# A change to a kernel

A Trainium2 kernel in Tile. Each change is traced through the code before it is run; then its result is given, and at the end why.

## The inputs

From the reference program:

~~~python
D_MODEL = 1024
BATCH = 1
SEQ = 512
DEPTH = 1
DEC_BATCH = 8
DEC_SEQ = 1
PAST_LEN = 4096
PAGE_SIZE = 128
CONV_W = 4
D_RNN = 1280
RG_BLOCK = 128
RG_BLOCKS = D_RNN // RG_BLOCK
RG_C = 8.0
GDN_HEADS = 8
GDN_DK = 128
GDN_DV = 128
GDN_KW = GDN_HEADS * GDN_DK
GDN_VW = GDN_HEADS * GDN_DV
GDN_CONV_C = 2 * GDN_KW + GDN_VW
GDN_CHUNK = 64
MLA_HEADS = 8
Q_LORA = 384
KV_LORA = 256
QK_NOPE = 64
QK_ROPE = 32
V_HEAD = 128
MLA_VW = MLA_HEADS * V_HEAD
MLA_SCALE = (QK_NOPE + QK_ROPE) ** -0.5
ROPE_BASE = 10000.0
Q_BLOCK = 128
D_FF = ((8 * D_MODEL // 3 + 255) // 256) * 256
N_BRANCH = 3
IN_SIZES = (D_RNN, D_RNN, GDN_CONV_C, GDN_VW, GDN_HEADS, GDN_HEADS, Q_LORA, KV_LORA + QK_ROPE, N_BRANCH * D_MODEL)
N_IN = sum(IN_SIZES)
EPS = 1e-6
kernel_name = 'hybrid_rglru_gdn_mla_adaln_step'
~~~

The reference program's inputs, by name, type and shape:

~~~text
x_prompt: float32 [1, 512, 1024]
x_sample: float32 [8, 1, 1024]
cache_ckv: float32 [1, 320, 128, 256]
cache_krope: float32 [1, 320, 128, 32]
state_rg_conv: float32 [1, 8, 3, 1280]
state_rg_h: float32 [1, 8, 1280]
state_gdn_conv: float32 [1, 8, 3, 3072]
state_gdn_S: float32 [1, 8, 8, 128, 128]
page_table: int32 [8, 32]
c_prompt: float32 [1, 1024]
c_sample: float32 [8, 1024]
w_ada: float32 [1, 1024, 6144]
b_ada: float32 [1, 6144]
g_norm1: float32 [1, 1024]
g_norm2: float32 [1, 1024]
w_in: float32 [1, 1024, 10416]
rg_conv_w: float32 [1, 4, 1280]
rg_conv_b: float32 [1, 1280]
rg_wa: float32 [1, 10, 128, 128]
rg_ba: float32 [1, 1280]
rg_wx: float32 [1, 10, 128, 128]
rg_bx: float32 [1, 1280]
rg_lambda: float32 [1, 1280]
gdn_conv_w: float32 [1, 4, 3072]
gdn_A_log: float32 [1, 8]
gdn_dt_bias: float32 [1, 8]
gdn_norm_g: float32 [1, 128]
mla_q_norm_g: float32 [1, 384]
w_uq: float32 [1, 384, 768]
mla_kv_norm_g: float32 [1, 256]
w_ukv: float32 [1, 256, 1536]
w_rg_proj: float32 [1, 1280, 1024]
w_gdn_proj: float32 [1, 1024, 1024]
w_mla_proj: float32 [1, 1024, 1024]
w_o: float32 [1, 1024, 1024]
w_ffn_in: float32 [1, 1024, 5632]
w_ffn_out: float32 [1, 2816, 1024]
g_final: float32 [1024]
~~~

## The kernel

This version passes the check below. Parts that the changes do not touch are left out, as marked.

~~~python
from contextlib import ExitStack, nullcontext
from itertools import chain, islice, product
import numpy as np
import concourse.bass as bass
import concourse.tile as tile
from concourse import mybir
F32 = mybir.dt.float32
F32R = mybir.dt.float32r
BF16 = mybir.dt.bfloat16
I32 = mybir.dt.int32
AF = mybir.ActivationFunctionType
ALU = mybir.AluOpType
# ... lines 13 to 19 left out
NT = 2 * HB
CW = 544
EPS = 1e-6
H = 8
SCALE = float(96 ** -0.5)
# ... lines 25 to 29 left out
for _name, _w in (("gn1", 8), ("gn2", 8), ("gf", 8), ("bada", 48), ("rgw", 40), ("rgb", 10), ("rba", 10),
                  ("rbx", 10), ("lam", 10), ("gw", 96), ("alog", 8), ("dtb", 8), ("gng", 1), ("qng", 3),
                  ("kng", 2), ("h0", 80), ("cT", 72)):
    _PRM[_name] = (_n, _w)
    _n += _w
NPRM = _n
_CST = {}
_n = 0
for _name, _w in (("ident", 128), ("ones", 128), ("neg", 128), ("css", 2),
                  ("eps", 4), ("eye8", 64), ("selkr", 128), ("sele", 128), ("selo", 128), ("mj", 4),
                  ("s9", 9), ("h16", 2), ("rep", 128), ("nlo", 2), ("s8", 8)):
# ... lines 41 to 48 stand in the diff
VBUF = 5
DL = 8
GL = 5
FILL = (4, 4, 3, 1, 3)
def view2(t):
    return t.rearrange("p (a b) -> p a b", a=2)
def pr(t):
    return view2(t)[:, :, 0:256]
def sm(t):
# ... lines 58 to 64 left out
def build(tc, I, O):
    with ExitStack() as es:
        emit(es, tc, I, O)
def emit(es, tc, I, O):
    nc = tc.nc
    V, A, G, TE, SP = nc.vector, nc.scalar, nc.gpsimd, nc.tensor, nc.sync
    def pool(name, **kw):
        return tc.tile_pool(name=name, bufs=1, reuse_waits="tile", **kw)
    cp = es.enter_context(tc.tile_pool(name="cst", bufs=1))
    wp = es.enter_context(tc.tile_pool(name="wp", bufs=2))
    dr = es.enter_context(tc.tile_pool(name="dr", bufs=1, space=DRAM))
    cst = cp.tile([128, NCST], F32, name="cst")
    prm = cp.tile([128, NPRM], F32, name="prm")
    SP.dma_start(prm, I["prm"])
    def C(n):
        a, w = _CST[n]
        return cst[:, a:a + w]
    def Pm(n):
        a, w = _PRM[n]
        return prm[:, a:a + w]
    ident, ones = C("ident"), C("ones")
    e1 = C("eps")[:, 0:1]
    e2 = C("eps")[:, 1:2]
    zero1 = C("eps")[:, 3:4]
# ... lines 89 to 94 left out
    def s_tile(tag="s"):
        return bank.get(tag, bank["pool"]).tile([128, 512], F32, tag=tag, name=tag, bufs=bank["bufs"][tag])
    def P2(t):
        return t[:, :, 0:HB]
    queue = [SP]
    def load(src, n, p=wp, bufs=2):
        raw = p.tile([128, 1024], F32, tag="raw", name="raw", bufs=bufs)
        queue[0].dma_start(raw[:, :n], src)
        return raw
    def split(raw, n, p=wp, bufs=2):
        hi = p.tile([128, 1024], F32R, tag="whi", name="whi", bufs=bufs)
        lo = p.tile([128, 1024], F32R, tag="wlo", name="wlo", bufs=bufs)
        A.activation(hi[:, :n], raw[:, :n], AF.Copy)
# ... lines 108 to 111 left out
    def gemm(pt, ws, xs, nk, k0=0, start=True, stop=True, halves=((0, 1),), ks=None):
# ... lines 113 to 119 left out
    def hilo(p, src, tag, bufs=None):
# ... lines 121 to 123 left out
        A.activation(hi, src, AF.Copy)
        V.tensor_tensor(lo, src, hi, ALU.subtract)
        return hi, lo
    mod = cp.tile([128, 48, 9], F32, name="mod")
    sc = cp.tile([128, 8, 32], F32, name="sc")
    ab1 = cp.tile([128, 8, 9], F32, name="ab1")
    ab2 = cp.tile([128, 8, 9], F32, name="ab2")
    cT = Pm("cT").rearrange("p (k n) -> p k n", k=8)
    G.memset(sc, 0.0)
    A.activation(ab1, cT, AF.Tanh, scale=0.5)
    V.scalar_tensor_tensor(sc[:, :, 0:9], ab1, 1.0, cT, ALU.add, ALU.mult)
    V.tensor_scalar(sc[:, :, 0:9], sc[:, :, 0:9], 0.5, None, ALU.mult)
    def ada_a(i, p, bufs):
        wa = [p.tile([128, 1024], F32, tag="wa", name="wa", bufs=bufs) for _ in range(2)]
        for r in range(2):
            SP.dma_start(wa[r], I["w_ada"][i, r])
        pt = s_tile()
        for r in range(2):
            w = wa[r].rearrange("p (t n) -> p t n", t=4)
            for j in range(4):
                TE.matmul(pt[32 * j:32 * j + 32, 0:256], sc[:, 4 * r + j, :], w[:, j, :], start=r == 0, stop=r == 1)
        md = p.tile([128, 256], F32, tag="md", name="md", bufs=2)
        A.activation(md, pt[:, 0:256], AF.Copy)
        return md
    def ada_b(i, md):
        p2 = s_tile()
# ... lines 150 to 157 stand in the diff
        for i, c in enumerate((0, 128, 132)):
            TE.matmul(pt[:, i:i + 1], ss[:, o + c:o + c + 128], ones[:, 0:1], start=True, stop=True)
        r = p.tile([128, 2, 3], F32, tag="r3", name="r3", bufs=2)
        A.activation(r[:, 0], pt[:, 0:3], AF.Sqrt, scale=1.0 / n, bias=e1)
        V.reciprocal(r[:, 1], r[:, 0])
        for i, (c, w) in enumerate(((0, 128), (128, 128), (256, 4))):
            TE.matmul(rs[:, c:c + w], r[:, 1, i:i + 1].to_broadcast([128, 128]), ident[:, 128 - w:128],
                      start=True, stop=True)
        return rs[:, 0:HB]
    def sum_squares(p, tiles, tag, bufs, w=NT):
# ... lines 168 to 175 left out
    def rstd(p, n, ss, tag, bufs, w=NT, tiles=None):
        rs = p.tile([128, w], F32, tag=tag, name="rs", bufs=bufs)[:, 0:NT]
        for a in range(2):
            A.activation(rs[:, a * HB:(a + 1) * HB], rstd_half(ss, n, a, p, tiles and tiles()), AF.Copy)
        return rs
    def modulate(p, xt, rs, ab, sh, hi, lo, k):
# ... lines 182 to 184 left out
        A.activation(pr(hf), pr(xn), AF.Identity, scale=ab[:, k, 0:1], bias=sh[:, k, 0:1])
# ... lines 186 to 188 left out
        A.activation(hi, hf, AF.Copy)
# ... lines 190 to 192 left out
    Qst = cp.tile([96, 3, 8, 32], F32, name="Qst")
# ... lines 194 to 197 left out
    V.tensor_scalar(gng, Pm("gng"), 0.5, None, ALU.mult)
    osf = cp.tile([128, 8, 8], F32, name="osf")
    omS = cp.tile([128, 8, 8], F32, name="omS")
    G.memset(Qst, 0.0)
    d_cq = dr.tile([3, 128, NT], F32, name="d_cq")
# ... lines 203 to 207 left out
    with ExitStack() as pha:
# ... lines 209 to 211 left out
        with ExitStack() as sub:
# ... lines 213 to 215 left out
            for k in range(8):
                SP.dma_start(xt[k], I["xT"][k])
            SP.dma_start(cst, I["cst"])
# ... lines 219 to 223 left out
            for k in range(8 + 2):
                if k < 8:
                    mds[k] = ada_a(k, p0, 12)
                if 1 <= k < 9:
                    ada_b(k - 1, mds.pop(k - 1))
# ... lines 229 to 268 left out
        with ExitStack() as sub:
            pa = sub.enter_context(pool("pa"))
            psum(sub, "psa", mm=2, s=2, c=2)
            def tg_tile(name):
                return pa.tile([128, CW], F32, tag="tg", name=name, bufs=4)
            def cw_tile(name):
                return pa.tile([128, CW], F32, tag="cw", name=name, bufs=6)
# ... lines 276 to 297 left out
            SP.dma_start(ct[64:128, 0:NT], I["csk"])
            pt = win_gemm(0)
            kr = tg_tile("kr")
            A.activation(view2(kr[:, 0:NT])[0:64], P2(pt)[0:64], AF.Copy)
            V.tensor_tensor(view2(kr[:, 0:NT])[64:128], P2(pt)[64:128], view2(ct[:, 0:NT])[64:128], ALU.mult)
            ab = pa.tile([64, 8], F32, name="ab")
            V.tensor_copy(ab.rearrange("p (a b) -> p a b", a=2), sm(kr[:, 0:NT])[0:64])
            pt = s_tile()
            for c in range(4):
                TE.transpose(pt[:, c * 64:(c + 1) * 64], kr[0:64, off(c):off(c) + 128], ident[0:64, 0:64])
            TE.transpose(pt[0:8, 256:320], ab, ident[0:64, 0:64])
            ptv = pt[:, 0:320].rearrange("p (c u h) -> p c u h", c=5, u=2)[:, :, :, 0:8]
            sx = pa.tile([128, 4, 50], F32, name="sx")
            bx = pa.tile([128, 5, 8], F32, name="bx")
            G.memset(sx[:, 3], 0.0)
            G.memset(bx[:, 4], 0.0)
            x5 = sx[:, 3, 0:40].rearrange("p (c h) -> p c h", c=5)
            dtb = Pm("dtb").unsqueeze(1)
            V.tensor_tensor(x5[:, 0:4], ptv[:, 0:4, 0], dtb.to_broadcast([128, 4, 8]), ALU.add)
            V.tensor_tensor(x5[0:8, 4], ptv[0:8, 4, 0], Pm("dtb")[0:8], ALU.add)
            A.activation(bx[:, 0:4], ptv[:, 0:4, 1], AF.Tanh, scale=0.5)
            A.activation(bx[0:8, 4], ptv[0:8, 4, 1], AF.Tanh, scale=0.5)
            V.tensor_scalar(gb[:, :, 1], bx[:, 0:4], 0.5, 0.5, ALU.mult, ALU.add)
            V.tensor_scalar(egS[:, 1], bx[0:8, 4], -0.5, -0.5, ALU.mult, ALU.add)
            V.tensor_scalar(sx[:, 3, 40:50], Pm("lam"), -1.0, None, ALU.mult)
            sp = softplus(sx[:, 3], [sx[:, i] for i in range(3)])
            V.tensor_scalar(lc[:, 0], sp[:, 40:50], -4.0, None, ALU.mult)
            V.tensor_scalar(lc[:, 1], sp[:, 40:50], 2.0, None, ALU.mult)
            nea = pa.tile([128, 8], F32, name="nea")
            A.activation(nea, Pm("alog"), AF.Exp)
            gx = sx[:, 0, 0:40].rearrange("p (c h) -> p c h", c=5)
            V.scalar_tensor_tensor(gx, sp[:, 0:40].rearrange("p (c h) -> p c h", c=5), -1.0,
                                   nea.unsqueeze(1).to_broadcast([128, 5, 8]), ALU.mult, ALU.mult)
            A.activation(egS[:, 0], gx[0:8, 4], AF.Exp)
            tri = pa.tile([128, 128], F32, tag="jk", name="tri", bufs=2)
            V.tensor_scalar(tri, C("neg"), -1.0, None, ALU.is_ge)
            pt = s_tile()
# ... lines 335 to 338 left out
            pt = s_tile()
            for c in range(4):
                TE.transpose(pt[0:8, c * 128:(c + 1) * 128], gb[:, c, 0, :], ident)
            A.activation(R, pt[0:8, :], AF.Copy)
            d_R = dr.tile([8, 512], F32, name="d_R")
            SP.dma_start(d_R, R)
            def rotary_key():
                pk = mm_tile()
                for a in range(2):
                    TE.matmul(pk[:, a, 0:HB], C("selkr")[64:128, :], kr[64:128, a * HB:(a + 1) * HB], start=True, stop=True)
                kf = tg_tile("kf")[:, 0:NT]
                A.activation(view2(kf), P2(pk), AF.Copy)
                SP.dma_start(O["krope"], kf[0:32, :])
                SP.dma_start(d_kr.rearrange("p (a b) -> p a b", a=2), pr(kf))
                V.tensor_copy(kns[64:96, 2].rearrange("p (a b) -> p a b", a=2), sm(kf)[64:96])
            def latent(lo, n, gname, dst, small, out):
                um = []
                for i in range(n):
                    pt = win_gemm(lo + i)
                    u = cw_tile("um")[:, 0:NT]
                    A.activation(view2(u), P2(pt), AF.Copy)
                    um.append(u)
                rs = rstd(pa, 128 * n, sum_squares(pa, um, "tg", 4, CW), "tg", 4, CW)
                for i in range(n):
                    V.scalar_tensor_tensor(um[i], um[i], Pm(gname)[:, i:i + 1], rs, ALU.mult, ALU.mult)
                    SP.dma_start(dst[i], um[i])
                    if out is not None:
                        SP.dma_start(out[i], um[i])
# ... lines 367 to 399 stand in the diff
                                     d_ck.rearrange("c p n -> (c p) n")[96 * t:96 * t + n, a * HB + 256:a * HB + 260])
            gst = pa.tile([128, 24, 35], F32, name="gst")
            nbg = pa.tile([128, 24, 27], F32, name="nbg")
            SP.dma_start(gst, I["st_gdn"])
            def b4(t):
                return t.rearrange("p (c i) -> p c i", c=4)
            gw = Pm("gw").rearrange("p (n j) -> p n j", j=4)
            def rsqrt4(x, name):
                y = pa.tile([128, 2, 4], F32, tag="rsq", name=name, bufs=4)
# ... lines 409 to 411 left out
                for _ in range(4):
# ... lines 413 to 416 left out
            def g_tile(tag, bufs):
                return pa.tile([128, 512], F32, tag=tag, name=tag, bufs=bufs)
            def sm_tile(tag, n, bufs):
                return pa.tile([128, n], F32, tag=tag, name=tag, bufs=bufs)
            def prepare(p):
                hs, qkv = [], []
                Np = pa.tile([128, 8, 128], F32, tag="Np", name="Np", bufs=2)
                for u in range(2):
                    hd = 2 * p + u
                    qk = pa.tile([128, 2, CW], F32, tag="qk", name="qk", bufs=4)
                    vf = pa.tile([128, CW], F32, tag="vf", name="vf", bufs=2)
                    pg = g_tile("pg", 2)
                    SP.dma_start(pg, d_R[hd:hd + 1].to_broadcast([128, 512]))
                    qkv.append((qk, vf, pg))
                    for w in (1, 2, 0):
                        n = 3 * hd + w
                        pt = win_gemm(6 + n)
                        y = conv(pa, pt, gst[:, n], gw[:, n], zero1, nbg[:, n], cw_tile("cy"))
                        th = cw_tile("th")
                        A.activation(th, y, AF.Tanh, scale=0.5)
                        dst = vf if w == 2 else qk[:, w]
                        V.scalar_tensor_tensor(dst, th, 1.0, y, ALU.add, ALU.mult)
                        G.tensor_copy(G3[:, w, hd, :], dst[:, 0:32:4])
                for u, (qk, vf, pg) in enumerate(qkv):
                    hd = 2 * p + u
                    E = g_tile("E", 1)
                    for c in range(4):
                        V.scalar_tensor_tensor(E[:, c * 128:(c + 1) * 128], pg[:, c * 128:(c + 1) * 128],
                                               gb[:, c, 0, hd:hd + 1], C("neg"), ALU.subtract, ALU.add)
                    A.activation(E, E, AF.Exp)
                    gl = pa.tile([128, 2, 4], F32, tag="gl", name="gl", bufs=4)
                    V.tensor_copy(gl[:, 0], pg[:, 127:512:128])
                    V.tensor_tensor(gl[:, 1], gl[:, 0], gb[:, :, 0, hd], ALU.subtract)
                    A.activation(gl, gl, AF.Exp)
                    st = pa.tile([128, 4, 4], F32, tag="st", name="st", bufs=4)
                    jk = sm_tile("jk", 128, 2)
                    pq = s_tile()
                    for c in range(4):
                        TE.transpose(pq[:, c * 128:(c + 1) * 128], qk[:, 0, 32 + c * 128:160 + c * 128], ident)
                    for c in range(4):
                        A.activation(jk, pq[:, c * 128:(c + 1) * 128], AF.Square, accum_out=st[:, 0, c:c + 1])
                    ptk, ptv = s_tile(), s_tile()
                    for c in range(4):
                        TE.transpose(ptk[:, c * 128:(c + 1) * 128], qk[:, 1, 32 + c * 128:160 + c * 128], ident)
                    for c in range(4):
                        TE.transpose(ptv[:, c * 128:(c + 1) * 128], vf[:, 32 + c * 128:160 + c * 128], ident)
# ... lines 463 to 468 left out
                    V.tensor_tensor(st[:, 3], st[:, 3], gb[:, :, 1, hd], ALU.mult)
                    kdec, vs, At = g_tile("kdec", 4), g_tile("vs", 4), g_tile("At", 4)
                    V.tensor_tensor(b4(kdec), b4(ptk), gl[:, 1].unsqueeze(2).to_broadcast([128, 4, 128]), ALU.mult)
# ... lines 472 to 493 left out
            def c_tile(tag, n):
                return pa.tile([128, 8, n], F32, tag=tag, name=tag, bufs=1)
# ... lines 496 to 522 left out
            def double(p, N, Z6):
# ... lines 524 to 532 left out
                pb = s_tile("c")
# ... lines 534 to 550 left out
                for q in (0, 64):
                    a, b = slice(q, q + 32), slice(q + 32, q + 64)
                    pb = s_tile("c")
# ... lines 554 to 564 left out
                a, b = slice(0, 64), slice(64, 128)
                B2 = pa.tile([128, 8, 64], F32, tag="B2", name="B2", bufs=1)
                pb = s_tile("c")
                for c in range(8):
                    TE.matmul(pb[b, c * 64:(c + 1) * 64], N[a, c, b], Y64[:, c], start=True, stop=True)
                A.activation(B2[b], pb[b, 0:512].rearrange("p (c j) -> p c j", c=8), AF.Copy)
                pz = s_tile("c")
# ... lines 572 to 575 left out
            def chunks(p, Z, hs):
                S, os_ = [None, None], [g_tile("o", 2) for _ in range(2)]
                for c in range(4):
                    sl = slice(c * 128, (c + 1) * 128)
                    fl = slice(32 + c * 128, 160 + c * 128)
                    pu = [s_tile("c") for _ in range(2)]
# ... lines 582 to 588 left out
                    for u in range(2):
                        TE.matmul(pu[u][:, 128:256], Z[:, 4 * u + c], rhs[u], start=True, stop=True)
                        x = sm_tile("U", 128, 3)
                        V.tensor_scalar(x, pu[u][:, 128:256], hs[u][1][:, 3, c:c + 1], None, ALU.mult)
                        U.append(x)
                    for u in range(2):
# ... lines 595 to 600 left out
                        Sn.append(x)
                    for u in range(2):
                        po = s_tile()
                        if c:
                            TE.matmul(po[:, 0:128], hs[u][0][:, 0, fl], S[u], start=True, stop=True)
                            x = sm_tile("os", 128, 2)
                            A.activation(x, po[:, 0:128], AF.Copy, scale=eg[:, 0, c, 2 * p + u:2 * p + u + 1])
                        TE.matmul(po[:, 128:256], hs[u][5][:, sl], U[u], start=True, stop=True)
                        if c:
                            V.tensor_tensor(os_[u][:, sl], x, po[:, 128:256], ALU.add)
                        else:
                            A.activation(os_[u][:, sl], po[:, 128:256], AF.Copy)
                    S = Sn
                for u in range(2):
                    o, st = os_[u], hs[u][1]
                    SP.dma_start(O["gS_p"][:, 2 * p + u, :], S[u])
                    sr = pa.tile([128, 4], F32, tag="sr", name="sr", bufs=2)
# ... lines 618 to 623 left out
                    for c in range(4):
                        A.activation(o[:, c * 128:(c + 1) * 128], o[:, c * 128:(c + 1) * 128], AF.Copy, scale=ro[:, c:c + 1])
                return os_
            def zgate(hd, o):
                pt = win_gemm(30 + hd)
                tz = tg_tile("tz")[:, 0:NT]
                A.activation(view2(tz), P2(pt), AF.Tanh, scale=0.5)
                V.scalar_tensor_tensor(view2(tz), view2(tz), 1.0, P2(pt), ALU.add, ALU.mult)
                G.tensor_copy(zz_s[:, hd, :].rearrange("p (a b) -> p a b", a=2), sm(tz))
                pt = s_tile()
                for c in range(4):
                    TE.transpose(pt[:, c * 128:(c + 1) * 128], o[:, c * 128:(c + 1) * 128], ident)
                V.scalar_tensor_tensor(pr(tz), view2(pt), gng, pr(tz), ALU.mult, ALU.mult)
                SP.dma_start(d_og[hd].rearrange("p (a b) -> p a b", a=2), pr(tz))
# ... lines 638 to 644 stand in the diff
            fill(FILL[4])
            for p in range(4):
                Z = double(p, Np, Z6)
                os_ = chunks(p, Z, hs)
                if p < 3:
                    Np, hs = prepare(p + 1)
                    Z6 = diagonal(p + 1, Np)
# ... lines 652 to 658 stand in the diff
                    sample_queries(cqs)
                fill(FILL[p])
            SP.dma_start(O["gconv"], nbg)
        def lru_steps(p):
            def tg_tile(name):
                return p.tile([128, CW], F32, tag="tg", name=name, bufs=4)
            def cw_tile(name):
                return p.tile([128, CW], F32, tag="cw", name=name, bufs=6)
            rst = p.tile([128, 10, 35], F32, name="rst")
            nbr = p.tile([128, 10, 27], F32, name="nbr")
            A.dma_start(rst, I["st_rg"])
            hout = p.tile([128, 10, 9], F32, name="hout")
            rw4 = Pm("rgw").rearrange("p (n j) -> p n j", j=4)
            hb = p.tile([128, 2, 10], F32, name="hb")
            V.tensor_scalar(hb[:, 0], Pm("rba"), 0.5, None, ALU.mult)
            V.tensor_scalar(hb[:, 1], Pm("rbx"), 0.5, None, ALU.mult)
            h0 = Pm("h0").rearrange("p (n s) -> p n s", n=10)
            lru_x, lru_h = {}, {}
            def lru_a(n):
                pt = win_gemm(38 + n)
                xc = conv(p, pt, rst[:, n], rw4[:, n], Pm("rgb")[:, n:n + 1], nbr[:, n],
                          p.tile([128, CW], F32, tag="xc", name="xc", bufs=2))
                rgr = p.tile([128, 256], F32, tag="rgr", name="rgr", bufs=1)
                SP.dma_start(rgr, I["w_rg2"][n])
                lru_x[n] = xc, hilo(p, rgr, "rgw", bufs=1), hilo(p, xc, "xc", bufs=2)
            def lru_b(n):
                xc, (wh, wl), (xh, xl) = lru_x.pop(n)
                tt = []
                for w in range(2):
                    sl = slice(w * 128, w * 128 + 128)
                    t_ = cw_tile(f"t{w}")
                    for a in range(2):
                        ca = slice(a * 272, (a + 1) * 272)
                        pw = s_tile()
                        for i, (a_, b_) in enumerate(((wh, xh), (wh, xl), (wl, xh))):
                            TE.matmul(pw[:, 0:272], a_[:, sl], b_[:, ca], start=i == 0, stop=i == 2)
                        A.activation(t_[:, ca], pw[:, 0:272], AF.Tanh, scale=0.5, bias=hb[:, w, n:n + 1])
                    tt.append(t_)
                tr, ti = tt
                ex, th = cw_tile("ex"), cw_tile("th")
# ... lines 699 to 707 left out
                V.tensor_tensor_scan(hs[:, 32:CW], th[:, 32:CW], ti[:, 32:CW], 0.0, ALU.mult, ALU.add)
# ... lines 709 to 711 left out
                G.tensor_copy(hout[:, n, 0:1], hs[:, CW - 1:CW])
                lru_h[n] = hs
            def lru_c(n):
# ... lines 715 to 724 left out
                SP.dma_start(d_ro[n], ge)
            lru_a(0)
            yield
            for n in range(10):
                if n < 9:
                    lru_a(n + 1)
                    yield
# ... lines 732 to 736 left out
        def delta_samples(pz):
# ... lines 738 to 765 left out
            for t in range(2):
# ... lines 767 to 776 left out
                for j in range(4):
                    hd = 4 * t + j
# ... lines 779 to 783 left out
                for j in range(4):
                    hd = 4 * t + j
# ... lines 786 to 814 left out
                for a in range(2):
# ... lines 816 to 818 left out
                    for j in range(4):
                        hd = 4 * t + j
# ... lines 821 to 843 left out
        pb = smp.enter_context(pool("pb", side="right"))
        pss = smp.enter_context(tc.tile_pool(name="pss", bufs=1, space=PSUM, side="right", reuse_waits="tile"))
        def a_tile(tag):
            return pss.tile([128, 512], F32, tag=tag, name=tag)
# ... lines 848 to 860 left out
        def sample_part(g, part, st, opt):
            SC = pb.tile([128, 1024], F32, tag="SC", name="SC", bufs=2)
            mx = pb.tile([128, 8], F32, tag="mx", name="mx", bufs=2)
            for blk in range(4):
# ... lines 865 to 878 left out
                po = a_tile("sp")
                for t in range(3):
                    for j in range(4):
                        TE.matmul(po[32 * j:32 * j + 32, 0:256], Qst[:, t, 4 * g + j, :], cts[j][:, :, t, :],
                                  start=t == 0, stop=t == 2)
                V.reduce_max(mx[:, blk:blk + 1], po[:, 0:256], axis=AX.X)
                A.activation(SC[:, blk * 256:(blk + 1) * 256], po[:, 0:256], AF.Copy)
                yield
# ... lines 887 to 890 left out
            pa = a_tile("sa")
            for tg in range(4):
                if tg % 2 == 0:
                    vts = []
                    for j in range(4):
                        vt = pb.tile([128, 1024], F32, tag="cv", name="cv", bufs=VBUF)
                        G.indirect_dma_start(vt, None, I["ckv2"], bass.IndirectOffsetOnAxis(
                            ap=vix[:, (4 * g + j) * 4 + part, tg // 2:tg // 2 + 1], axis=0))
                        vts.append(vt)
                ptp = a_tile("sp")
                for t in range(2):
                    TE.transpose(ptp[:, t * 128:(t + 1) * 128], SCv[:, tg * 2 + t], ident)
                PTt = pb.tile([128, 256], F32, tag="PT", name="PT", bufs=2)
                A.activation(PTt, ptp[:, 0:256], AF.Copy)
                for t in range(2):
                    o = (tg % 2 * 2 + t) * 256
                    for j in range(4):
                        TE.matmul(pa[32 * j:32 * j + 32, 0:256], PTt[:, t * 128 + 32 * j:t * 128 + 32 * j + 32],
                                  vts[j][:, o:o + 256], start=tg == 0 and t == 0, stop=tg == 3 and t == 1)
                if tg < 3:
                    yield
            A.activation(opt[:, part], pa[:, 0:256], AF.Copy)
            yield
        def sample_group(g):
            st = pb.tile([128, 4, 8], F32, tag="stt", name="st", bufs=2)
            opt = pb.tile([128, 5, 256], F32, tag="opt", name="opt")
            for part in range(4):
                yield from sample_part(g, part, st, opt)
            uv = [pb.tile([128, 1024], F32, tag="cv", name="uv", bufs=VBUF) for _ in range(2)]
            for c in range(2):
                SP.dma_start(uv[c], I["w_uv"][c])
            pn = a_tile("sa")
            for t in range(3):
                for j in range(4):
                    TE.matmul(pn[32 * j:32 * j + 32, 0:4], Qst[:, t, 4 * g + j, :], kns[:, t, 4 * g:4 * g + 4],
                              start=t == 0, stop=t == 2)
            n4 = pb.tile([128, 4], F32, tag="n4", name="n4", bufs=2)
            V.tensor_tensor(n4, pn[:, 0:4], C("mj"), ALU.mult)
            V.reduce_sum(st[:, 0, 4:5], n4, axis=AX.X)
            G.memset(st[:, 1, 4:5], 1.0)
            pbk = a_tile("sp")
            cb = pb.tile([128, 2, 128], F32, tag="PT", name="cb", bufs=2)
            for c in range(2):
                V.tensor_copy(cb[:, c].rearrange("p (j n) -> p j n", j=4),
                              ckv_s[:, c, 4 * g:4 * g + 4].unsqueeze(2).to_broadcast([128, 4, 32]))
                TE.matmul(pbk[:, c * 128:(c + 1) * 128], cb[:, c], ident, start=True, stop=True)
            A.activation(opt[:, 4], pbk[:, 0:256], AF.Copy)
# ... lines 938 to 942 left out
            V.reciprocal(st[:, 3, 3:4], st[:, 3, 2:3])
            V.tensor_scalar(st[:, 2, 0:5], st[:, 2, 0:5], st[:, 3, 3:4], None, ALU.mult)
            ol = opt[:, 0]
            V.tensor_scalar(ol, ol, st[:, 2, 0:1], None, ALU.mult)
            for i in range(1, 5):
                V.scalar_tensor_tensor(ol, opt[:, i], st[:, 2, i:i + 1], ol, ALU.mult, ALU.add)
            yield
            pt = a_tile("sp")
# ... lines 951 to 965 stand in the diff
            due[0] += n
            for _ in islice(samples, int(due[0])):
                pass
            due[0] -= int(due[0])
        with ExitStack() as sub:
            psum(sub, "psz", mm=2, s=2)
            pz = sub.enter_context(pool("pz"))
            dl = delta_samples(pz)
            for i, _ in enumerate(lru_steps(pz)):
                if i >= DL:
                    for _ in islice(dl, 1):
                        pass
                steps(STEPS[3])
                if i % GL == GL - 1:
                    for d in islice(gates, 1):
                        gate(d, pz.tile([128, CW], F32, tag="tg", name="gt", bufs=4)[:, 0:NT])
            for _ in dl:
                pass
            for d in gates:
                gate(d, pz.tile([128, CW], F32, tag="tg", name="gt", bufs=4)[:, 0:NT])
                steps(STEPS[0])
    d_om = dr.tile([8, 128, 512], F32, name="d_om")
    with ExitStack() as sub:
# ... lines 989 to 992 left out
        def values(lat):
            uvs = [wload(I["w_uv"][c], 1024) for c in range(2)]
            for b in range(4):
# ... lines 996 to 1002 left out
                A.activation(view2(vv[:, b]), pt, AF.Copy)
# ... lines 1004 to 1013 left out
        with ExitStack() as sub2:
            pl = sub2.enter_context(pool("pl"))
            psum(sub2, "psl", mm=2, s=1)
            csq = pl.tile([128, 2, 512], F32, name="csq")
            krp = pl.tile([128, 512], F32, name="krp")
            lat = {}
            for nm, src, n in (("ck", d_ck, 2), ("cq", d_cq, 3)):
                for i in range(n):
                    f = pl.tile([128, NT], F32, tag="bf", name="bf", bufs=2)
                    SP.dma_start(f, src[i])
                    lat[nm, i] = hilo(pl, f, f"{nm}{i}", bufs=1)
            SP.dma_start(csq, I["csq"])
            SP.dma_start(krp, d_kr)
            V.tensor_copy(mbf[:, 0], ident)
            pt = s_tile()
            TE.transpose(pt[:, 0:128], C("neg"), ident)
            V.tensor_copy(mbf[:, 1], pt[:, 0:128])
            values(lat)
            for p in range(4):
                pt = lat_gemm(lat, wload(I["w_uk"][p], 256), 0, "ck", 2)
                kt = ph.tile([128, 2, 512], F32, name=f"kt{p}")
                for u in range(2):
                    lo_, hi_ = slice(64 * u, 64 * u + 64), slice(64 - 64 * u, 128 - 64 * u)
                    A.activation(view2(kt[lo_, u]), pt[lo_, :, 0:256], AF.Copy)
# ... lines 1038 to 1046 left out
        pp = sub.enter_context(pool("pp"))
# ... lines 1048 to 1064 left out
        def attend(p, b, Ps, po):
            n = 128 * (b + 1)
            for u in range(2):
                hd = 2 * p + u
                pT = s_tile("h")
                for kb in range(b + 1):
                    TE.transpose(pT[:, kb * 128:(kb + 1) * 128], Ps[u][:, kb * 128:(kb + 1) * 128], ident)
                PTt = pp.tile([128, 512], F32, tag="PTm", name="PTm", bufs=3)
                A.activation(PTt[:, 0:n], pT[:, 0:n], AF.Copy)
                for kb in range(b + 1):
                    TE.matmul(po[u][:, b * 128:n], vv[:, kb, hd * 128:(hd + 1) * 128], PTt[:, kb * 128:(kb + 1) * 128],
# ... lines 1076 to 1078 left out
        for i, (p, b) in enumerate(order):
            if b == 0:
                po = [s_tile("ho") for _ in range(2)]
            nxt = scores(*order[i + 1]) if i < 15 else None
            attend(p, b, Ps, po)
            Ps = nxt
            steps(STEPS[1])
            if b == 3:
                for u in range(2):
                    om = pp.tile([128, 512], F32, tag="om", name="om", bufs=2)
                    V.tensor_copy(om, po[u])
                    SP.dma_start(d_om[2 * p + u], om)
# ... lines 1091 to 1093 left out
    with ExitStack() as sub:
        pg = sub.enter_context(pool("pg"))
        def fetch(src, n, samples):
            xh, xl = [], []
            for k in range(n):
# ... lines 1099 to 1101 left out
                else:
                    queue[0].dma_start(pr(f), src[k].rearrange("p (a b) -> p a b", a=2))
                    G.tensor_copy(sm(f), samples[:, k, :].rearrange("p (a b) -> p a b", a=2))
                a_, b_ = hilo(pg, f, "br", bufs=18)
                xh.append(a_)
                xl.append(b_)
            return xh, xl
        def merge(xs, nk, w, gate0, first, then=None):
            for d in range(8):
# ... lines 1111 to 1113 left out
                pp = mm_tile()
                n0 = nk if nk <= 8 else nk // 2
                for k0 in range(0, nk, n0):
                    ws = wload(I[w][d, :, k0 * 128:(k0 + n0) * 128], n0 * 128)
                    gemm(pp, ws, xs, n0, k0=k0, start=k0 == 0, stop=k0 + n0 == nk)
                if first:
                    V.scalar_tensor_tensor(view2(macc[d]), view2(tg), 1.0, P2(pp), ALU.add, ALU.mult)
                else:
                    V.scalar_tensor_tensor(view2(tg), view2(tg), 1.0, P2(pp), ALU.add, ALU.mult)
# ... lines 1123 to 1126 left out
        merge(fetch(d_og, 8, osf), 8, "w_gdn", 8, False)
        steps(99)
        smp.close()
        queue[0] = SP
        pw = es.enter_context(pool("pw", side="right"))
        pw_sub = ExitStack()
        wm = pw_sub.enter_context(pool("wm", side="right"))
        mhl = []
        psw = es.enter_context(tc.tile_pool(name="psw", bufs=1, space=PSUM, side="right", reuse_waits="tile"))
# ... lines 1136 to 1147 stand in the diff
    x1 = [x1a[:, k] for k in range(8)]
    for k in range(2):
        A.dma_start(x1[k], I["xT"][k])
    gt = fp.tile([128, 2, 8, 9], F32, name="gt")
    ss = fp.tile([128, NT], F32, name="ss")
    sqt = fp.tile([128, 4], F32, name="sqt")
    def residual(d, i, pt, a=None, square=True):
        if d == 0:
            V.tensor_scalar(gt[:, i], mod[:, 16 + 24 * i:24 + 24 * i], 0.5, None, ALU.mult)
        sl = slice(0, 2) if a is None else slice(a, a + 1)
# ... lines 1158 to 1165 left out
                A.activation(sqt[:, 0:1], ss[:, 0:1], AF.Sqrt)
            if d:
                V.tensor_tensor(view2(ss)[:, sl], view2(ss)[:, sl], view2(sq)[:, sl], ALU.add)
    h2h = [fp.tile([128, NT], F32R, name=f"h2h{k}") for k in range(8)]
    h2l = [fp.tile([128, NT], F32R, name=f"h2l{k}") for k in range(8)]
    with pool("wo") as wo:
        mh, ml = zip(*mhl)
        for d in range(7):
            if d < 6:
# ... lines 1175 to 1189 stand in the diff
                                   Pm("gn2")[:, k:k + 1].to_broadcast([128, 9]), ALU.add, ALU.mult)
            modulate(wo, x1[k], rs, ab2, mod[:, 24:32], h2h[k], h2l[k], k)
    pw_sub.close()
    with pool("f2") as f2:
        for half in range(2):
            fh, fl = [], []
            for f in range(11):
                n = half * 11 + f
                ada(1)
                pg = mm_tile()
                gemm(pg, wload(I["w_f1"][n], 1024), (h2h, h2l), 8)
                pu = mm_tile()
                gemm(pu, wload(I["w_f1"][22 + n], 1024), (h2h, h2l), 8)
# ... lines 1203 to 1207 left out
                fh.append(a_)
                fl.append(b_)
            for d in range(8):
                ws = [(wload(I["w_f2"][d, :, (half * 11 + k0) * 128:(half * 11 + k0 + nk) * 128], nk * 128), k0, nk)
                      for k0, nk in ((0, 6), (6, 5))]
                if half == 0 or d < 7:
# ... lines 1214 to 1217 left out
                    if half:
                        A.activation(x1[d], x1[d], AF.Copy, scale=Pm("gf")[:, d:d + 1])
                    continue
                rs = []
                for a in range(2):
                    sl = slice(a * HB, (a + 1) * HB)
# ... lines 1224 to 1227 left out
                    A.activation(x1[7][:, sl], x1[7][:, sl], AF.Copy, scale=Pm("gf")[:, 7:8])
                    rf = f2.tile([128, HB], F32, tag="rf", name="rf", bufs=2)
                    A.activation(rf, rstd_half(ss, D, a, f2), AF.Copy)
                    rs.append(rf)
                for a in range(2):
                    sl = slice(a * HB, (a + 1) * HB)
                    for k in range(8):
                        e = G if k in (1, 4, 6) else V
                        e.tensor_tensor(x1[k][:, sl], x1[k][:, sl], rs[a], ALU.mult)
                        if k % 2:
                            SP.dma_start(O["y"][k - 1:k + 1, :, sl].rearrange("k p n -> p k n"), x1a[:, k - 1:k + 1, sl])
# ... lines 1239 to 1243 left out
def tiles(W, cols):
    K = W.shape[0]
    return W[:, cols].reshape(K // 128, 128, len(cols)).transpose(1, 0, 2).reshape(128, -1)
def consts():
    c = np.zeros((128, NCST), np.float32)
    def put(n, v):
        a, w = _CST[n]
        c[:, a:a + w] = np.asarray(v).reshape(128, w)
    p = np.arange(128)[:, None]
    q = np.arange(128)[None, :]
    put("ident", p == q)
# ... lines 1255 to 1257 left out
    css = np.full((128, 2), SCALE, np.float32)
    css[64:128, 0] = np.concatenate([cos, sin])[:, 0] * np.float32(SCALE)
    css[0:64, 1] = css[64:128, 0]
    put("css", css)
    put("eps", np.tile(np.array([EPS, 4 * EPS, 512 * EPS * EPS, 0.0]), (128, 1)))
    put("eye8", np.tile(np.eye(8).reshape(1, 64), (128, 1)))
# ... lines 1264 to 1266 left out
    put("sele", s)
    put("selo", np.roll(s, 64, 0))
# ... lines 1269 to 1281 left out
def prep(x):
    x = {k: np.asarray(v) for k, v in x.items()}
    r = {}
    r["xT"] = h260(x["x_prompt"][0], x["x_sample"][:, 0]).T.reshape(8, 128, NT)
    prm = np.zeros((128, NPRM), np.float32)
    def put(n, v):
        a, w = _PRM[n]
        v = np.asarray(v)
        prm[:v.shape[0], a:a + w] = v.reshape(v.shape[0], w)
    def fm(v, n):
        return v.reshape(n, 128).T
# ... lines 1293 to 1295 left out
    put("bada", fm(x["b_ada"][0], 48))
    put("rgw", x["rg_conv_w"][0].reshape(4, 10, 128).transpose(2, 1, 0))
    for a, b in (("rgb", "rg_conv_b"), ("rba", "rg_ba"), ("rbx", "rg_bx"), ("lam", "rg_lambda")):
        put(a, fm(x[b][0], 10))
    put("gw", x["gdn_conv_w"][0].reshape(4, 3, 8, 128).transpose(3, 2, 1, 0))
    put("alog", np.tile(x["gdn_A_log"], (128, 1)))
    put("dtb", np.tile(x["gdn_dt_bias"], (128, 1)))
    put("gng", x["gdn_norm_g"][0][:, None])
    put("qng", fm(x["mla_q_norm_g"][0], 3))
    put("kng", fm(x["mla_kv_norm_g"][0], 2))
    put("h0", x["state_rg_h"][0].reshape(8, 10, 128).transpose(2, 1, 0))
    put("cT", np.concatenate([x["c_prompt"], x["c_sample"]]).reshape(9, 8, 128).transpose(2, 1, 0))
    r["prm"] = prm
    r["cst"] = consts()
# ... lines 1310 to 1315 stand in the diff
    tabs = np.repeat(np.concatenate([coss, sins]), 8, 1)
    r["csk"] = h260(tab.T, tabs.T).T
    csq = np.full((2, 128, 512), SCALE, np.float32)
    csq[0, 64:128] = tab * np.float32(SCALE)
    csq[1, 0:64] = tab * np.float32(SCALE)
    r["csq"] = csq.transpose(1, 0, 2).reshape(128, 1024)
    W = x["w_in"][0]
    Wz = np.concatenate([W, np.zeros((D, 1), np.float32)], 1)
    zc = W.shape[1]
# ... lines 1325 to 1328 left out
    def rng(a, n):
        for i in range(n):
            ch.append(tiles(W, a + i * 128 + np.arange(128)))
    rng(O_MQ, 3)
    rng(O_MKV, 2)
    for hd in range(8):
        for w in range(3):
            rng(O_QKV + w * 1024 + hd * 128, 1)
# ... lines 1337 to 1341 left out
    U = x["w_uq"][0]
    uq = []
    for hd in range(8):
        nope = hd * 96 + np.arange(64)
        ro = hd * 96 + 64 + np.arange(32)
        cols = [nope, ro, np.roll(ro, -16)] if hd % 2 == 0 else [ro, np.roll(ro, -16), nope]
        uq.append(tiles(U, np.concatenate(cols)))
    r["w_uq"] = np.stack([np.concatenate(uq[2 * i:2 * i + 2], 1) for i in range(4)])
    UK = x["w_ukv"][0].reshape(256, 8, 192)
    uk, uv = UK[:, :, :64], UK[:, :, 64:]
    r["w_ukT"] = uk.transpose(1, 2, 0).reshape(4, 128, 256).transpose(1, 0, 2).reshape(128, 1024)
    r["w_uk"] = np.stack([tiles(uk.reshape(256, 512), i * 128 + np.arange(128)) for i in range(4)])
    r["w_uv"] = uv.reshape(2, 128, 1024)
    sg = x["state_gdn_conv"][0].reshape(8, 3, 3, 8, 128).transpose(4, 3, 2, 0, 1).reshape(128, 24, 8, 3)
    for n, (nc_, src) in {"st_gdn": (24, sg),
                          "st_rg": (10, x["state_rg_conv"][0].reshape(8, 3, 10, 128).transpose(3, 2, 0, 1))}.items():
# ... lines 1358 to 1361 left out
    r["S0"] = x["state_gdn_S"][0].reshape(2, 4, 8, 128, 128).transpose(2, 0, 3, 1, 4).reshape(8, 2, 128, 512)
# ... lines 1363 to 1373 left out
    r["ckvT"] = kk.reshape(NPOOL, 128, 3, 96).transpose(0, 3, 2, 1).reshape(NPOOL * 96, 384)
    r["ckv2"] = ck.reshape(NPOOL * 32, 1024)
    pt = x["page_table"].astype(np.int32)
    r["pt"] = pt.reshape(1, 256)
    r["ptk"] = np.tile(pt.reshape(1, 256), (128, 1))
    r["ptv"] = np.repeat(pt.reshape(8, 4, 8).transpose(2, 0, 1).reshape(8, 32), 16, 0)
# ... lines 1380 to 1402 left out
def kernel(**inputs):
# ... lines 1404 to 1407 left out
    I = {n: nc.dram_tensor(f"in_{n}", a.shape, mybir.dt.from_np(a.dtype), kind="ExternalInput").ap()
# ... lines 1409 to 1414 left out
~~~

## The check

Each version is built for the chip and then run in the instruction-level simulator with its race detector on. The run must end, and the outputs must be finite and agree with the reference within bounds. A version can fail by a data race, a semaphore race, a deadlock, NaN or inf, wrong values, a read of memory that it has not written, or a refusal by the build. The simulator fills memory that was never written with NaN and refuses most reads of bytes that still belong to an earlier tile. Tile gives a tile its slot at its first write; tiles of one tag take their slots in the order in which the code first writes them, while other ready work may be reordered; a deadlock over slots is found when the kernel is built.

## Change 1, to the kernel above

~~~diff
--- before.py
+++ after.py
@@ -41,8 +41,7 @@
     _CST[_name] = (_n, _w)
     _n += _w
 NCST = _n
-ADA = ([(k, 8 + k) for k in range(8)] + [(k, k + 1) for k in range(16, 24, 2)] +
-       [(24 + k, 32 + k) for k in range(8)] + [(k, k + 1) for k in range(40, 48, 2)])
+ADA = [(k, 8 + k) for k in range(8)]
 EARLY = 3
 STEPS = (1, 1, 2, 1)
 POOLED = (1, 3, 5)
@@ -150,8 +149,27 @@
         for u, n in enumerate(ADA[i]):
             TE.matmul(p2[:, u * 16:u * 16 + 9], md[:, u * 128:(u + 1) * 128], C("s9"), start=True, stop=True)
             V.tensor_scalar(mod[:, n, :], p2[:, u * 16:u * 16 + 9], Pm("bada")[:, n:n + 1], None, ALU.add)
-    def ada_block(i, p, bufs):
-        ada_b(i, ada_a(i, p, bufs))
+    def ada_steps(p, bufs):
+        for b in range(4):
+            pt = s_tile()
+            for k in range(8):
+                wa = p.tile([128, 1024], F32, tag="wa", name="wa", bufs=bufs)
+                SP.dma_start(wa, I["w_ada2"][b, k])
+                for j in range(4):
+                    TE.matmul(pt[32 * j:32 * j + 32, 0:256], sc[:, k, :], wa[:, j * 256:(j + 1) * 256],
+                              start=k == 0, stop=k == 7)
+                yield
+            md = p.tile([128, 256], F32, tag="md", name="md", bufs=2)
+            A.activation(md, pt[:, 0:256], AF.Copy)
+            p2 = s_tile()
+            for u in range(2):
+                TE.transpose(p2[:, u * 128:(u + 1) * 128], md[:, u * 128:(u + 1) * 128], ident)
+            n = slice(16 + 8 * b, 24 + 8 * b)
+            V.tensor_tensor(mod[:, n].rearrange("p (j u) s -> p u j s", u=2),
+                            p2[:, 0:256].rearrange("p (u j s) -> p u j s", u=2, j=4)[:, :, :, 0:9],
+                            Pm("bada")[:, n].rearrange("p (j u) -> p u j", u=2).unsqueeze(3).to_broadcast([128, 2, 4, 9]),
+                            ALU.add)
+            yield
     def rstd_half(ss, n, a, p, tiles=None):
         o = a * HB
         pt, rs = tiles or (s_tile(), s_tile())
@@ -367,33 +385,42 @@
                     V.tensor_copy(small[:, i, :].rearrange("p (a b) -> p a b", a=2), sm(um[i]))
             def sample_queries(cqs):
                 pq = s_tile()
-                for pp in range(4):
-                    rw = pa.tile([128, 2, CW], F32, tag="qk", name="rw", bufs=4).rearrange("p a b -> p (a b)")
-                    SP.dma_start(rw[:, 0:768], I["w_uq"][pp])
-                    for u in range(2):
-                        hd = 2 * pp + u
-                        for k in range(3):
-                            TE.matmul(pq[:, hd * 8:hd * 8 + 8], rw[:, (u * 3 + k) * 128:(u * 3 + k + 1) * 128],
-                                      cqs[:, k, :], start=k == 0, stop=k == 2)
-                qs = pa.tile([128, 8, 8], F32, name="qs")
-                pqv = pq[:, 0:64].rearrange("p (h s) -> p h s", h=8)
+                for p in (0, 2):
+                    rws = []
+                    for pp in (p, p + 1):
+                        rw = pa.tile([128, 2, CW], F32, tag="qk", name="rw", bufs=4).rearrange("p a b -> p (a b)")
+                        SP.dma_start(rw[:, 0:768], I["w_uq"][pp])
+                        rws.append(rw[:, 0:768].rearrange("p (u k n) -> p u k n", u=2, k=3))
+                    for k in range(3):
+                        for i in range(2):
+                            TE.matmul(pq[32 * (p + i):32 * (p + i) + 32, 0:256], cqs[:, k, :], rws[i][:, :, k, :],
+                                      start=k == 0, stop=k == 2)
+                x = cw_tile("x")[:, 0:256]
+                A.activation(x, pq[:, 0:256], AF.Copy)
+                pt = s_tile()
                 for u in range(2):
-                    V.tensor_scalar(qs[:, u:8:2, :], pqv[:, u:8:2, :], C("css")[:, u:u + 1], None, ALU.mult)
+                    TE.transpose(pt[:, u * 128:(u + 1) * 128], x[:, u * 128:(u + 1) * 128], ident)
+                ptv = pt[:, 0:256].rearrange("p (u h s) -> p u h s", u=2, h=4)
+                for u in range(2):
+                    V.tensor_scalar(qs[:, u:8:2, 0:8], ptv[:, u, :, 0:8], C("css")[:, u:u + 1], None, ALU.mult)
                 rw = pa.tile([128, 2, CW], F32, tag="qk", name="rw", bufs=4).rearrange("p a b -> p (a b)")
                 SP.dma_start(rw[:, 0:1024], I["w_ukT"])
                 for u in range(2):
+                    pq = s_tile()
+                    for q in range(4):
+                        TE.matmul(pq[32 * q:32 * q + 32, 0:256], qs[64 * u:64 * u + 64, 2 * q + u, :],
+                                  rw[64 * u:64 * u + 64, q * 256:(q + 1) * 256], start=True, stop=True)
+                    x = cw_tile("x")[:, 0:256]
+                    A.activation(x, pq[:, 0:256], AF.Copy)
                     pl = s_tile()
-                    for q in range(4):
-                        for t in range(3):
-                            n = 96 if t < 2 else 64
-                            o = (t * 4 + q) * 8
-                            TE.matmul(pl[0:n, o:o + 8], rw[64 * u:64 * u + 64, q * 256 + t * 96:q * 256 + t * 96 + n],
-                                      qs[64 * u:64 * u + 64, 2 * q + u, :], start=True, stop=True)
-                    TE.matmul(pl[64:96, 128:160], C("selo" if u else "sele")[:, 64:96], qs[:, u:8:2, :], start=True, stop=True)
-                    plv = pl[:, 0:96].rearrange("p (t h s) -> p t s h", t=3, h=4)
+                    for t in range(3):
+                        n = 96 if t < 2 else 64
+                        TE.transpose(pl[0:n, t * 128:(t + 1) * 128], x[:, t * 96:t * 96 + n], ident)
+                    TE.matmul(pl[64:96, 384:416], C("selo" if u else "sele")[:, 64:96], qs[:, u:8:2, 0:8], start=True, stop=True)
+                    plv = pl[:, 0:384].rearrange("p (t h s) -> p t s h", t=3, h=4)[:, :, 0:8]
                     V.tensor_copy(Qst[:, 0:2, :, u:8:2], plv[0:96, 0:2])
                     V.tensor_copy(Qst[0:64, 2, :, u:8:2], plv[0:64, 2])
-                    V.tensor_copy(Qst[64:96, 2, :, u:8:2], pl[64:96, 128:160].rearrange("p (h s) -> p s h", h=4))
+                    V.tensor_copy(Qst[64:96, 2, :, u:8:2], pl[64:96, 384:416].rearrange("p (h s) -> p s h", h=4))
                 for t, n in ((0, 96), (1, 96), (2, 64)):
                     for a in range(2):
                         SP.dma_start(kns[0:n, t, 4 * a:4 * a + 4],
@@ -638,7 +665,10 @@
             def fill(n):
                 for d in islice(gates, n):
                     gate(d, tg_tile("gt")[:, 0:NT])
-            cqs = pa.tile([128, 3, 8], F32, name="cqs")
+            cqs = pa.tile([128, 3, 32], F32, name="cqs")
+            qs = pa.tile([128, 8, 32], F32, name="qs")
+            G.memset(cqs, 0.0)
+            G.memset(qs, 0.0)
             Np, hs = prepare(0)
             rotary_key()
             Z6 = diagonal(0, Np)
@@ -652,7 +682,7 @@
                 for u in range(2):
                     zgate(2 * p + u, os_[u])
                 if p == 0:
-                    latent(1, 3, "qng", d_cq, cqs, None)
+                    latent(1, 3, "qng", d_cq, cqs[:, :, 0:8], None)
                 if p == 1:
                     latent(4, 2, "kng", d_ck, ckv_s, O["ckv"])
                 if p == 2:
@@ -951,15 +981,23 @@
             for c in range(2):
                 TE.transpose(pt[:, c * 128:(c + 1) * 128], ol[:, c * 128:(c + 1) * 128], ident)
             olT = pb.tile([128, 256], F32, tag="PT", name="olT", bufs=2)
-            V.tensor_copy(olT, pt[:, 0:256])
+            V.tensor_copy(olT[:, 0:64].rearrange("p (c j h) -> p c j h", c=2, j=4),
+                          pt[:, 0:256].rearrange("p (c j h) -> p c j h", c=2, j=4)[:, :, :, 0:8])
             yield
             po = a_tile("sa")
-            olv = olT.rearrange("p (c j h) -> p c j h", c=2, j=4)
-            for hd in range(8):
-                for c in range(2):
-                    TE.matmul(po[:, hd * 4:hd * 4 + 4], uv[c][:, hd * 128:(hd + 1) * 128], olv[:, c, :, hd],
+            for c in range(2):
+                for i in range(4):
+                    TE.matmul(po[32 * i:32 * i + 32, 0:256], olT[:, c * 32:(c + 1) * 32], uv[c][:, i * 256:(i + 1) * 256],
                               start=c == 0, stop=c == 1)
-            V.tensor_copy(omS[:, :, 4 * g:4 * g + 4], po[:, 0:32].rearrange("p (h j) -> p h j", h=8))
+            of = pb.tile([128, 256], F32, tag="PT", name="of", bufs=2)
+            A.activation(of, po[:, 0:256], AF.Copy)
+            yield
+            pt = a_tile("sp")
+            for q in range(2):
+                TE.transpose(pt[:, q * 128:(q + 1) * 128], of[:, q * 128:(q + 1) * 128], ident)
+            for q in range(2):
+                V.tensor_copy(omS.rearrange("p (i q) s -> p i q s", q=2)[:, :, q, 4 * g:4 * g + 4],
+                              pt[:, q * 129:q * 129 + 136].rearrange("p (i x) -> p i x", i=4)[:, :, 0:32:8])
         samples = chain(sample_group(0), sample_group(1))
         due = [0]
         def steps(n):
@@ -1136,12 +1174,12 @@
         bank["s"] = psw
         bank["bufs"]["s"] = 2
         def ada(n):
-            for i in islice(adas, n):
-                ada_block(i, pw, 6)
-        adas = iter(range(8, 24))
+            for _ in islice(adas, n):
+                pass
+        adas = ada_steps(pw, 6)
         def then(d):
             mhl.append(hilo(wm, macc[d], "ma", bufs=8))
-            ada(d % 2)
+            ada(1 + d % 2)
         merge(fetch(d_om, 8, omS), 8, "w_mla", 16, False, then)
     fp = es.enter_context(pool("ff"))
     x1a = fp.tile([128, 8, NT], F32, name="x1")
@@ -1175,15 +1213,15 @@
                 A.dma_start(x1[d + 2], I["xT"][d + 2])
             pt = mm_tile()
             gemm(pt, wload(I["w_o"][d], 1024), (mh, ml), 8)
-            ada(1)
+            ada(2)
             residual(d, 0, pt)
+        ada(1)
         ws = wload(I["w_o"][7], 1024)
         rs = wo.tile([128, NT], F32, name="rs")
         for a in range(2):
             pt = mm_tile()
             gemm(pt, ws, (mh, ml), 8, halves=((a,),))
             residual(7, 0, pt, a)
-            ada(a)
             A.activation(rs[:, a * HB:(a + 1) * HB], rstd_half(ss, D, a, wo), AF.Copy)
         for k in range(8):
             V.scalar_tensor_tensor(ab2[:, k], mod[:, 32 + k], 1.0,
@@ -1310,6 +1348,7 @@
     wa = x["w_ada"][0]
     r["w_ada"] = np.stack([wa.reshape(2, 4, 128, 48, 128)[:, :, :, list(n)].transpose(0, 2, 1, 3, 4).reshape(2, 128, 1024)
                            for n in ADA])
+    r["w_ada2"] = wa[:, 2048:].reshape(8, 128, 4, 1024).transpose(2, 0, 1, 3)
     _, cos, sin = rope(np.arange(512))
     _, coss, sins = rope(np.array([4096.0]))
     tab = np.concatenate([cos, sin])
~~~

### Trace

1. Hunks in order.
 - `ADA` shrinks from 24 entries to 8.
 - `ada_block` gives way to the generator `ada_steps` (tags `wa`, `md`, PSUM `s`; writes `mod[:,16:48]`).
 - `sample_queries` is re-laid out (tags `qk`, `cw`, PSUM `s`; writes `qs`, `Qst`).
 - `cqs` and `qs` become 32 wide with a memset, and `latent` receives `cqs[:, :, 0:8]`.
 - The `sample_group` tail changes (tags `PT`, `sp`, `sa`; writes `omS`; one more yield).
 - `ada`, `then` and the `w_o` loop get new counts.
 - A host tensor `w_ada2` is added.

2. `w_ada2` layout. `wa[:, 2048:]` is 1024 x 4096. `reshape(8,128,4,1024).transpose(2,0,1,3)` gives `[b,k]` = rows 128k+p and columns 2048+1024b onward. That is [128,1024], the shape of the tile `wa`. `sc[:, k, :]` holds features 128k+p, as `put("cT", ...)` packs them, so the contraction matches. Row 32j+s, column u*128+c of `pt` is block 16+8b+2j+u. After the transpose it sits at column u*128+32j+s, which "(u j s)" with s=32 reads. The destination "(j u)" puts it at 16+8b+2j+u, and `bada` is viewed the same way. Columns 9..31 of `sc` are zero from `G.memset(sc, 0.0)`, so every row of `md` is finite.

3. Legality of that add. It has one PSUM input and one SBUF input. The Trainium skill's PSUM page allows VectorE one tensor input from PSUM. The free shape is (2,4,9), three free dimensions, and the Vector state page gives `tensor_tensor` three 3-D patterns. The SBUF page keeps the partition count in a separate channel field, so three free dimensions fit.

4. Accumulation over k in `pt`. Four groups are open at once in one bank, at partitions 32j. Does one `start` clear another? The PSUM page gives the zero region as the bank times the quadrants written, and the groups sit in different quadrants. All use K=128, so no second row tile enters.

5. `pt` is now held across yields, with `bank["bufs"]["s"] = 2`. `rstd_half` takes two `s` tiles; can it meet an open one? Each block makes nine yields: eight for k and one after the add.
 - `then` for d=0..7 asks 1,2,1,2,1,2,1,2 = 12; `zip(*mhl)` supplies `mh` and `ml` for eight k, so eight calls occurred.
 - `w_o` d=0..6 asks 14, total 26; `ada(1)` makes 27 = 3 x 9.
 - Blocks 0 to 2 are therefore closed when `rstd_half(ss, D, a, wo)` runs, and both slots can be had.
 - In `f2` the first nine `ada(1)` calls finish block 3, long before that phase's `rstd_half`.

 Inside a block `pt` and `p2` use exactly two slots, and `p2` is first written only after `md` has copied `pt`. Part of `residual` is left out; its `sq` is combined with `view2(ss)[:, sl]`, 260 per half, while a 512-wide `s` tile viewed in two gives 256, so `sq` is not one of these tiles.

6. Is `mod` ready at each read? `residual(0, 0)` reads 16:24 after 14 steps; block 0 ended at step 9. `ab2` reads 32:40 and `modulate` reads 24:32, both done by 27. `residual` with i=1 reads 40:48 in the d loop after f=10 of half 0; block 3 ended at f=8. The early loop still fills 0:16 from the eight entries. Every reader has its writer earlier in program order.

7. `sample_queries`, slots. It runs at p=2, after `prepare(3)` has taken two of four `qk` slots; those of pair 2 were last read in `chunks(2)`. Each pass wants two `rw` at once, and two are free. The second pass reuses them after the first pass's matmuls; the final `rw` needs one. The total stays at five. `s`: `pq` and `pt`, then per u `pq` and `pl`, never three live. `x` is a `cw` tile, copied before its transposes read it.

8. `sample_queries`, values. `rws[i][:, :, k, :]` is [128,2,128] against an output of 256; the existing `cts[j][:, :, t, :]` matmul has the same form. Host order is (u k n). Row 32pp+s, column u*128+n is head 2pp+u; transposed, it becomes column u*128+32h+s, which "(u h s)" reads into `qs[:, u:8:2, 0:8]`. Does anything read the padding unwritten? `G.memset(cqs, 0.0)` and `G.memset(qs, 0.0)` cover 8..31.

9. Second stage. `qs[64u:64u+64, 2q+u, :]` against `rw[64u:.., q*256:..]`: `w_ukT` has u*64+n on partitions, so nope rows align. One `pq` receives only row position 64u; u=1 gets another tile, so row tiles never share a live bank. Transposes write `pl[0:96, 0:256]` and `pl[0:64, 256:384]`; the select matmul writes `pl[64:96, 384:416]`. Its `start` clears bits of the quadrant, not data. Reads are `plv[0:96, 0:2]`, `plv[0:64, 2]` and 64:96 at 384:416, all written. (t s h) with s cut to 8 matches `Qst[:, 0:2, :, u:8:2]` = (2,8,4).

10. `sample_group` tail. `olT` uses only 0:64, and both matmul slices `c*32:(c+1)*32` lie inside that. `po` row 32i+8j+h, column q*128+v; wanted h=2i+q. Transposed column: q*128+32i+8j+2i+q = 129q+34i+8j. The view takes 136 columns as 4 x 34, stepping 8, four values. First (q=0,i=0,j=0): 0. Middle (q=1,i=2,j=1): 205 = 128+64+8+5, so h=5 = 2*2+1. Last: 129+102+24 = 255, inside the written 256; the slice bound 265 names no element read beyond. The destination is head 2i+q, samples 4g+j.

11. Slots and yields of the tail. `PT` has two slots: `of` follows `cb` and `olT`, and `cb` was last read by the `pbk` matmuls. The second `sp` tile follows the `olT` copy; `sa` follows the `n4` read. `uv` stays in its two `cv` slots as before. The printed yields come to about 36 per group, some 70 in all, below `steps(99)`, so the code after the last yield has run before `smp.close()`. `omS` is complete before `fetch(d_om, 8, omS)`.

12. Space. `cqs` grows by 288 bytes and `qs` by 768 per partition in `pa`; `wa`, `md`, `PT` and PSUM tile sizes are unchanged. The total for `pa` cannot be formed from the printed lines.

13. Weighing. No fault was found. The riskiest new access is the `s` tile held open over yields, closed by the lone `ada(1)` that brings the count to 27; next is the diagonal read with stride 34, closed by its largest index, 255. Remaining doubt lies in space and omitted lines. The forecast is a pass.

Verdict before the run: it passes the check (chance of passing: 88 in 100).

### Result

The version passed the check.

## Why change 1 passed

A near version deadlocked:

~~~text
DeadlockException: Deadlock detected!
Tile rw_5741 (needed by I-5742, InstDMACopy from kernel.py::390) is waiting for a slot of tag 'qk' of pool 'pa' (bufs=4); all of that tag's slots are held by qk_4956, qk_5173, rw_5737, rw_5739.
Tile U_6165 (needed by I-6166, InstTensorScalarPtr from kernel.py::617) is waiting for a slot of tag 'U' (without tag= or offset=, a tile's tag is its name) of pool 'pa' (bufs=3); all of that tag's slots are held by U_6136, U_6139, U_6162.
[cut]
~~~

From that version to this one:

~~~diff
--- before.py
+++ after.py
@@ -385,13 +385,15 @@
                     V.tensor_copy(small[:, i, :].rearrange("p (a b) -> p a b", a=2), sm(um[i]))
             def sample_queries(cqs):
-                rws = []
-                for pp in range(4):
-                    rw = pa.tile([128, 2, CW], F32, tag="qk", name="rw", bufs=4).rearrange("p a b -> p (a b)")
-                    SP.dma_start(rw[:, 0:768], I["w_uq"][pp])
-                    rws.append(rw[:, 0:768].rearrange("p (u k n) -> p u k n", u=2, k=3))
                 pq = s_tile()
-                for k in range(3):
-                    for pp in range(4):
-                        TE.matmul(pq[32 * pp:32 * pp + 32, 0:256], cqs[:, k, :], rws[pp][:, :, k, :], start=k == 0, stop=k == 2)
+                for p in (0, 2):
+                    rws = []
+                    for pp in (p, p + 1):
+                        rw = pa.tile([128, 2, CW], F32, tag="qk", name="rw", bufs=4).rearrange("p a b -> p (a b)")
+                        SP.dma_start(rw[:, 0:768], I["w_uq"][pp])
+                        rws.append(rw[:, 0:768].rearrange("p (u k n) -> p u k n", u=2, k=3))
+                    for k in range(3):
+                        for i in range(2):
+                            TE.matmul(pq[32 * (p + i):32 * (p + i) + 32, 0:256], cqs[:, k, :], rws[i][:, :, k, :],
+                                      start=k == 0, stop=k == 2)
                 x = cw_tile("x")[:, 0:256]
                 A.activation(x, pq[:, 0:256], AF.Copy)
~~~

The easiest place to break is the `qk` tag in `sample_queries`, with `bufs=4`. It runs at p=2, after `prepare(p + 1)` has written head pair 3's two `qk` tiles, whose queries `chunks(3)` reads later. Two slots remain.

The passing version has `for p in (0, 2):` with `rws = []` inside. Two `rw` tiles are loaded, all six of their matmuls follow, and only then does the next pair ask for slots. The kernel before the change also finished each `rw` inside its own `pp` trip.

The near version loaded all four first, then ran `for k in range(3):` outside `for pp in range(4):`. The message shows the result: `rw_5741` waits while `qk_4956`, `qk_5173`, `rw_5737` and `rw_5739` hold every slot. The first `rw` is last read at k=2, behind the k=0 matmul that needs the third tile. Those matmuls all write `pq`, so they likely keep code order and the slot never frees. The `U_6165` line is likely a consequence.

The deciding rule is the check's: a tile takes its slot at its first write, in code order within a tag. Here, demand must not exceed the two free slots before a last read.

On a chip. No chip run of this version is shown, and a pass in the simulator leaves that open.

The trace in hindsight. The forecast was right, and step 7 decided it: "Each pass wants two `rw` at once, and two are free." The near version's message confirms the two held `qk` tiles.

Step 11 is one too high in "about 36 per group": the printed yields are 4 + 3 + 1 = 8 per part, 32 for four parts, and 3 in the tail, so 35. Two groups give 70, as it says.

Step 13 is questionable in ranking the open `s` tile as "The riskiest new access": the tag the near version deadlocked on is `qk`, closed in step 7. The sum 12 + 14 + 1 = 27 holds.

Steps 5, 11 and 12 leave omitted lines or a space total open; the pass settles these for the build and the simulator only.

To carry over. When a change makes a matmul loop run over several loaded tiles with the contraction index outermost, count the tiles of that tag that must be live before the first one's last read, add those other code still holds, and compare with `bufs`.
